# A change to a kernel

A Trainium2 kernel in raw Bass. Each change is traced through the code before it is run; then its result is given, and at the end why.

## The inputs

From the reference program:

~~~python
D_MODEL = 1024
BATCH = 1
SEQ = 256
DEPTH = 2
D_SSD = D_MODEL
SSD_HEADDIM = 64
SSD_HEADS = D_SSD // SSD_HEADDIM
SSD_GROUPS = 4
HEADS_PER_GROUP = SSD_HEADS // SSD_GROUPS
SSD_STATE = 128
CHUNK = 128
CONV_WIDTH = 3
CONV_XBC = D_SSD + 2 * SSD_GROUPS * SSD_STATE
D_SC = D_MODEL
SC_GROUPS = 16
D_MIX = D_SSD + D_SC
D_FF = ((8 * D_MODEL // 3 + 255) // 256) * 256
RMS_EPS = 1e-5
DT_MIN = 1e-3
DT_MAX = 1e-1
IN_COLS = D_SSD + CONV_XBC + 2 * SSD_HEADS + 3 * D_SC
SPLIT_POINTS = (D_SSD,
                D_SSD + CONV_XBC,
                D_SSD + CONV_XBC + SSD_HEADS,
                D_SSD + CONV_XBC + 2 * SSD_HEADS,
                D_SSD + CONV_XBC + 2 * SSD_HEADS + D_SC,
                D_SSD + CONV_XBC + 2 * SSD_HEADS + 2 * D_SC)
_first_inputs = first_inputs
_narrow_inputs = first_inputs
HEAD_DIM = 64
POOL_WIDTH = D_MODEL // 4
POOL_WINDOWS = (2, 4, 8, 16)
N_POOL_GROUPS = len(POOL_WINDOWS)
CONV_WIDTH_2 = (3 * D_MODEL) // 8
TOP_K = 2
def setup_inputs(seed=0):
    out = dict(first_inputs(seed))
    for name, value in second_inputs(seed + 1).items():
        if name != "x":
            out[name + "_2"] = value
    return out
def setup_inputs(seed=0):
    import zlib
    import numpy as np
    out = dict(_drawn_inputs(seed))
    spreads = {}
    factors = {'ada_b_2': 8.0,
     'mix_norm_g_2': 8.0,
     'ffn_norm_g_2': 8.0,
     'pool_w_2': 4.392,
     'pool_scale_2': 8.0,
     'conv_w_2': 6.397,
     'conv_b_2': 64.0,
     'conv_ln_g_2': 51.566,
     'conv_ln_b_2': 64.0,
     'sgu_ln_g_2': 8.0,
     'sgu_ln_b_2': 8.0,
     'sgu_w_2': 2.691,
     'sgu_b_2': 8.0,
     'ffn_w_gate_2': 2.953,
     'ffn_w_up_2': 2.68,
     'ffn_w_down_2': 2.701,
     'router_w_2': 4.314,
     'router_b_2': 59.905,
     'moe_w_gate_2': 4.295,
     'moe_w_up_2': 3.96,
     'moe_w_down_2': 3.96}
    for name, (base, spread) in spreads.items():
        noise = np.random.default_rng([zlib.crc32(name.encode()), seed]).standard_normal(out[name].shape)
        drawn = base * np.exp(spread * noise) if base else spread * noise
        out[name] = __import__('jax').numpy.asarray(drawn.astype(out[name].dtype))
    for name, factor in factors.items():
        out[name] = (out[name] * factor).astype(out[name].dtype)
    return out
~~~

## The kernel

This version passes the check below. Parts that the changes do not touch are left out, as marked.

~~~python
from contextlib import ExitStack
import numpy as np
import concourse.bass as bass
from concourse import mybir
F32, F32R = mybir.dt.float32, mybir.dt.float32r
ACT, ALU = mybir.ActivationFunctionType, mybir.AluOpType
AX = mybir.AxisListType
P = 128
T = 256
D = 1024
KB = D // P
DEPTH = 2
HALF = T // 2
HEADS = 16
XBC = 16
NFF = 2816 // P
NEXP = 8
NFE = 3584 // P
GW = 512
GROUPS = NFE * P // GW
GU = 12 * GROUPS
CAP = P
MORE = 3
TAPS = 31
CB = 3
UW = KB * P
SLOTS = 6
PAIRS = SLOTS // 2
LEAD = 4
ADA = DEPTH * 48
DENSE = DEPTH * (48 + 16 + 3 * NFF) + DEPTH * (14 + 8) + 3 * NFF
UNITS = DENSE + NEXP * GU
EPS1, EPS2 = 1e-5, 1e-6
COLS = {}
def _columns():
    at = 0
    def add(name, width):
        nonlocal at
        COLS[name] = (at, width)
        at += width
# ... lines 41 to 54 left out
NCOLS = _columns()
def build(nc, w_hbm, ada_hbm, x_hbm, par_hbm, out_hbm):
    with ExitStack() as ctx:
        def sb(name, shape, dt=F32):
            return ctx.enter_context(nc.sbuf_tensor(name, shape, dt))
        def sem(name):
            return ctx.enter_context(nc.semaphore(name))
# ... lines 62 to 73 left out
        mod = sb("mod", [P, ADA])
# ... lines 75 to 83 left out
        bank = [ctx.enter_context(nc.psum_tensor(f"bank{b}", [P, 2, T], F32)) for b in range(8)]
        def cols(name):
            a, width = COLS[name]
            return par[:, a:a + width]
        def col(name, k=0, width=1):
            a = COLS[name][0] + k
            return par[:, a:a + width]
        def spreader(rows, k):
            a = COLS["ident"][0] + k
            return par[0:rows, a:a + 1].to_broadcast([rows, P])
# ... lines 94 to 98 left out
        def halves(a, n):
            return a.rearrange("p a t -> p (a t)").rearrange("p (k t) -> p k t", k=n)
        xgh, xgl = halves(mhi[:, 0:4, :], KB), halves(mlo[:, 0:4, :], KB)
        hth, htl = halves(mhi[:, 4:6, :], 4), halves(mlo[:, 4:6, :], 4)
        place = halves(mhi[:, 6:7, :], 2)
        xth, xtl = halves(nhi[:, :, :], 2), halves(nlo[:, :, :], 2)
        wplace, wplace_t, yg = halves(work[:, 0:1, :], 2), work[:, 1, :], halves(work[:, 2:6, :], 2)
# ... lines 106 to 112 left out
        PADW = T + 32
# ... lines 114 to 138 left out
            def __init__(self, u, n, j, i=0):
                self.cu, self.cn, self.cj, self.i = u, n, j, i
                self.u, self.n, self.j = u + 6 * i, n + 4 * i, j + 2 * i
                self.slot, self.bank, self.par = u % SLOTS, bank[4 + n % 4], j % 2
            def ahead(self, k):
                return At(self.cu + k, self.cn, self.cj, self.i)
        class Chain:
            def __init__(self, eng, name):
                self.eng, self.sem, self.n, self.i, self.step = eng, sem(name), 0, 0, 0
            def mark(self, ins):
                ins.then_inc(self.sem, 1)
                self.n += 1
            def wait(self):
                self.eng.wait_ge(self.sem, self.n + self.step * self.i)
            def link(self, ins):
                self.mark(ins)
                self.wait()
        XBC_ORDER = [8, 9, 10, 11, 12, 13, 14, 15, 0, 1, 2, 3, 4, 5, 6, 7]
# ... lines 157 to 159 left out
        def walk(eng, split, do, chain=None):
            u = n = j = m = 0
            def unit(kind, at, *args):
                split(at.ahead(LEAD))
                do[kind](at, *args)
            def one(kind, *args):
                nonlocal u, n
                unit(kind, At(u, n, 0), *args)
                u, n = u + 1, n + (kind != "mixdown")
            def ffn(kind, count, l, links):
                nonlocal u, n, j
                def pair(i):
                    for k in range(2):
                        a, b, c = u + 3 * k, n + 2 * k, j + k
                        unit(kind + "_gate", At(a, b, c, i), l)
                        unit(kind + "_up", At(a + 1, b + 1, c, i), l)
                        unit("down", At(a + 2, b + 2, c - 1, i), False, False)
                        do[kind + "_hid"](At(a + 2, b + 2, c, i), l)
# ... lines 178 to 263 left out
                    m += 1
                    ffn("d", NFF, l, 0)
                    do["residual"](u, 48 * l + 40)
            do["norm"](m, EPS2, "whole")
            m += 1
            assert u == DENSE, u
            def group(q, g, first):
                i, t = 14 * q + 2 * g, GROUPS * q + g
                for k in range(4):
                    unit("e_gate", At(u + k, 0, 0, i), k, t)
                for k in range(4):
                    unit("e_up", At(u + 4 + k, 0, 0, i), k, t)
                do["e_turn"](t)
                for k in range(4):
                    unit("e_down", At(u + 8 + k, 0, 0, i), k, t, first)
            do["route"](n)
            passes = eng.value_load(itab[0:1, 15:16], min_val=NEXP, max_val=NEXP + MORE)
            with eng.Fori(0, passes) as q:
                do["gather"](q)
                if do["peels"]:
                    group(q, 0, True)
                    with eng.Fori(1, GROUPS) as g:
                        group(q, g, False)
                else:
                    with eng.Fori(0, GROUPS) as g:
                        group(q, g, False)
                do["scatter"](q, u)
            do["experts_done"](passes)
            do["norm"](m, EPS2, "last")
        SPLIT_BEFORE = [0, 1, 2, 3, 4, 4, 5, 6, 7, 7]
        def gain(m, k):
            if m < 5:
                return col(("norm10", "norm20", "norm11", "norm21", "final1")[m], k)
            return col("final2", k) if m == 9 else modg[:, m - 5, k:k + 1]
        def shift(m, k):
            a = 48 * ((m - 5) // 2) + 24 * ((m - 5) % 2) + k
            return mod[:, a:a + 1]
        def nothing(*args):
            pass
        @block.sync
        def _(sp):
            def load(k, src):
                sp.dma_start(raw[:, 2 * k:2 * k + 2, :].rearrange("p a t -> p (a t)"), src).then_inc(loaded[k], 16)
            for k in range(PAIRS):
                load(k, w_hbm[k])
                sp.dma_start(adaring[:, k, :], ada_hbm[k]).then_inc(ada_in[k], 16)
            with sp.Fori(0, ADA // SLOTS - 1) as i:
                for k in range(PAIRS):
                    src = ada_hbm[PAIRS * i + (PAIRS + k)]
                    used = sp.snap(SLOTS * i + (2 * k + 2))
                    sp.wait_ge(s["ada_used"], used)
                    sp.dma_start(adaring[:, k, :], src).then_inc(ada_in[k], 16)
            pairs = DENSE // 2 + PAIRS
            turns = (pairs - PAIRS) // PAIRS
            with sp.Fori(0, turns) as i:
                for k in range(PAIRS):
                    src = w_hbm[PAIRS * i + (PAIRS + k)]
                    used = sp.snap(SLOTS * i + (2 * k + 2))
                    sp.wait_ge(s["lo_ready"], used)
                    load(k, src)
            for p in range(PAIRS * (turns + 1), pairs):
                sp.wait_ge(s["lo_ready"], 2 * (p - PAIRS) + 2)
                load(p % PAIRS, w_hbm[p])
            sp.wait_ge(s["tab_ready"], 1)
            passes = sp.value_load(itab[0:1, 15:16], min_val=NEXP, max_val=NEXP + MORE)
            with sp.Fori(0, passes) as q:
                own = sp.value_load(itab[0:1, bass.ds(q, 1)], min_val=0, max_val=NEXP - 1)
                following = sp.value_load(itab[0:1, bass.ds(q + 1, 1)], min_val=0, max_val=NEXP - 1)
                with sp.Fori(1, GU // SLOTS) as i:
                    for k in range(PAIRS):
                        src = w_hbm[own * (GU // 2) + (PAIRS * i + (DENSE // 2 + k))]
                        used = sp.snap(GU * q + (SLOTS * i + (DENSE - SLOTS + 2 * k + 2)))
                        sp.wait_ge(s["lo_ready"], used)
                        load((DENSE // 2 + k) % PAIRS, src)
                for k in range(PAIRS):
                    src = w_hbm[following * (GU // 2) + (DENSE // 2 + k)]
                    used = sp.snap(GU * q + (GU + DENSE - SLOTS + 2 * k + 2))
                    sp.wait_ge(s["lo_ready"], used)
                    load((DENSE // 2 + k) % PAIRS, src)
            sp.wait_ge(s["fin_ready"], KB)
            sp.dma_start(out_hbm, nf.rearrange("p k t -> p (k t)")).then_inc(s["out_stored"], 16)
            sp.wait_ge(s["out_stored"], 16)
        @block.tensor
        def _(pe):
            mm = nc.tensor.matmul
            fresh = [0]
            def three(out, slot, tile, xh, xl, start, stop):
                w = slice(tile * P, tile * P + P)
                mm(out, whi[:, slot, w], xh, start=start, stop=False, skip_group_check=True)
                mm(out, wlo[:, slot, w], xh, start=False, stop=False, skip_group_check=True)
                return mm(out, whi[:, slot, w], xl, start=False, stop=stop, skip_group_check=True)
            def up(at, *args):
                pe.wait_ge(s["lo_ready"], at.u + 1)
                if at.cn >= 4:
# ... lines 358 to 364 left out
                last.then_inc(s["unit_done"], 1)
            def down_tiles(at, xh, xl, first, final):
                for o in range(KB):
                    last = three(bank[o // 2][:, o % 2, :], at.slot, o, xh, xl, first and o % 2 == 0, final)
                last.then_inc(s["unit_done"], 1)
            def mixdown(at, order, b, first, final):
                pe.wait_ge(s["lo_ready"], at.u + 1)
                pe.wait_ge(s["mlo_ready"], order + (4 if first and order >= MIX2 else 1))
                down_tiles(at, mhi[:, b, :], mlo[:, b, :], first, final)
            def down(at, first, final):
                pe.wait_ge(s["lo_ready"], at.u + 1)
                pe.wait_ge(s["alo_ready"], at.j + 1)
                down_tiles(at, ahi[:, at.par, :], alo[:, at.par, :], first, final)
            def norm(m, eps, how):
                for k in range(KB):
                    if k % 2 == 0:
                        pe.wait_ge(s["sq_ready"], 4 * m + k // 2 + 1)
                    last = mm(bank[0][:, 0, :], cols("ones"), nf[:, k, :], start=k == 0, stop=k == KB - 1)
                last.then_inc(s["ssq_ready"], 1)
                if how in ("first", "split", "shift"):
                    fresh[0] = SPLIT_BEFORE[m] + 1
# ... lines 386 to 433 left out
            def ssd_out(l, j):
                it = 8 * l + j
                pe.wait_ge(s["xtok_ready"], it + 1)
                for r in range(2):
                    pe.wait_ge(s["prod_ready"], 2 * it + r + 1)
                    for c in range(2):
                        last = mm(bank[3][64 * r:64 * r + 64, 0, :], xtok[:, it % 2, c, 64 * r:64 * r + 64],
                                  prod[:, r, 2 * c:2 * c + 2, :].rearrange("p a b -> p (a b)"),
                                  start=c == 0, stop=c == 1)
                last.then_inc(s["y_ready"], 1)
            def group_norm(at, l):
                for g in range(4):
                    if g % 2 == 0:
                        pe.wait_ge(s["psum_free"], at.n - 3 + g // 2)
                    pe.wait_ge(s["ysq_ready"], 8 * l + 2 * g + 2)
                    b = bank[4 + (at.cn + g // 2) % 4]
                    for k in range(2):
                        last = mm(b[:, g % 2, :], cols("ones"), xs[:, 2 * g + k, :], start=k == 0, stop=k == 1)
                    last.then_inc(s["gssq_ready"], 1)
            def sums(at, count, src):
                pe.wait_ge(s["psum_free"], at.n - 3)
                if count % 2:
                    pe.wait_ge(s["psum_free"], at.n)
                else:
                    pe.wait_ge(s["conv_ready"], count // 2)
                for b in range(CB):
                    last = mm(at.bank[:, 0, :], cols("ones"), src[:, b, :], start=b == 0, stop=b == CB - 1)
                last.then_inc(s["sum_ready"], 1)
            def squares(at, count, src):
                pe.wait_ge(s["csq_ready"], count)
                for b in range(CB):
                    last = mm(at.bank[:, 1, :], cols("ones"), sq3[:, b, :], start=b == 0, stop=b == CB - 1)
                last.then_inc(s["cssq_ready"], 1)
            def sgu_turn(l):
                pe.wait_ge(s["vn_ready"], l + 1)
                for c in range(2):
                    out = bank[1 + c][:, :, :].rearrange("p a t -> p (a t)")
                    for b in range(CB):
                        last = nc.tensor.transpose(out[:, P * b:P * b + P], vv[:, b, HALF * c:HALF * c + HALF],
                                                   cols("ident"))
                    last.then_inc(s["vtp_ready"], 1)
# ... lines 475 to 485 left out
            def su(at, l, b):
                up(at)
                if b < 2:
                    pe.wait_ge(s["diff_ready"], 2 * l + b + 1)
                    mm(bank[(3, 0)[b]][:, 0, :], col(f"pw{l}", P * b, P), pl[:, 4 + b, 16:16 + T],
                       start=True, stop=True).then_inc(s["pool_ready"], 1)
            def wide(b):
                return bank[b][:, :, :].rearrange("p a t -> p (a t)")
            def route(n):
                pe.wait_ge(s["n_ready"], KB * 8)
                pe.wait_ge(s["psum_free"], n)
# ... lines 497 to 513 left out
                mm(o[:, 16:24], ones, sel[:, 0:8], start=True, stop=False)
                mm(o[:, 16:24], ones, sel[:, 8:16], start=False, stop=True).then_inc(s["count_ready"], 1)
                pe.wait_ge(s["xtl_ready"], 4)
                pe.wait_ge(s["tab_ready"], 1)
            def moved(out, xh, xl, slot, w, start, stop):
                mm(out, xh, whi[:, slot, w], start=start, stop=False, skip_group_check=True)
                mm(out, xh, wlo[:, slot, w], start=False, stop=False, skip_group_check=True)
                return mm(out, xl, whi[:, slot, w], start=False, stop=stop, skip_group_check=True)
            def gather(q):
                pe.wait_ge(s["hadd_ready"], q + 1)
                pe.wait_ge(s["place_ready"], 2 * q + 1)
                for x, b in ((xth, 2), (xtl, 4)):
                    for k in range(KB):
                        for c in range(2):
                            last = mm(wide(b + k // 4)[:, P * (k % 4):P * (k % 4) + P],
                                      x[:, c, P * k:P * k + P], place[:, c, :], start=c == 0, stop=c == 1)
                    last.then_inc(s["xg_ready"], 1)
                pe.wait_ge(s["place_ready"], 2 * q + 2)
                for c in range(2):
                    last = nc.tensor.transpose(wide(6)[:, HALF * c:HALF * c + HALF], wplace[:, c, :], cols("ident"))
                last.then_inc(s["wpt_ready"], 1)
                pe.wait_ge(s["xgh_ready"], q + 1)
                pe.wait_ge(s["xgl_ready"], q + 1)
                pe.wait_ge(s["wptv_ready"], q + 1)
            def e_hidden(at, k, b):
                pe.wait_ge(s["lo_ready"], at.u + 1)
                for kk in range(2):
                    x = 2 * k + kk
                    last = moved(wide(b), xgh[:, x, :], xgl[:, x, :], at.slot, slice(GW * kk, GW * kk + GW),
                                 x == 0, x == KB - 1)
                last.then_inc(s["unit_done"], 1)
            def e_gate(at, k, t):
                if k == 0:
                    pe.wait_ge(s["silu_ready"], 3 * NFF + t)
                e_hidden(at, k, 4)
            def e_up(at, k, t):
                if k == 0:
                    pe.wait_ge(s["hid_ready"], 2 * NFF + t)
                e_hidden(at, k, 5)
            def e_turn(t):
                pe.wait_ge(s["hid_ready"], 2 * NFF + 1 + t)
                for b in range(4):
                    last = nc.tensor.transpose(wide(6)[:, P * b:P * b + P], eh[:, b, :], cols("ident"))
                last.then_inc(s["ht_ready"], 1)
            def e_down(at, k, t, first):
                pe.wait_ge(s["lo_ready"], at.u + 1)
                if k == 0:
                    pe.wait_ge(s["alo_ready"], 3 * NFF + 1 + t)
                for b in range(2):
                    last = moved(wide(b), hth[:, k, :], htl[:, k, :], at.slot, slice(GW * b, GW * b + GW),
                                 first and k == 0, k == 3)
                last.then_inc(s["unit_done"], 1)
            def scatter(q, u):
                pe.wait_ge(s["yg_ready"], 2 * q + 2)
                for o in range(KB):
                    last = mm(bank[2 + o // 2][:, o % 2, :], yg[:, o // 4, P * (o % 4):P * (o % 4) + P],
                              wplace_t, start=True, stop=True)
                last.then_inc(s["ys_ready"], 1)
            pe.wait_ge(s["par_in"], 16)
            pe.sem_inc(s["ada_done"], 3)
            with pe.Fori(0, ADA // (3 * KB)) as i:
                for g in range(3):
# ... lines 576 to 580 left out
            walk(pe, nothing, {
                "norm": norm, "xbc": up, "dt": dt, "xbc_last": nothing, "sc_c": up, "sc_v": up, "sc_b": up,
                "z": up, "ssd_scores": ssd_scores, "ssd_out": ssd_out, "mixdown": mixdown,
                "group_norm": group_norm, "residual": nothing, "f_gate": up, "f_up": up, "f_hid": nothing,
                "d_gate": up, "d_up": up, "d_hid": nothing,
                "down": down, "sv": up, "cgate": up, "cval": up, "sums": sums, "squares": squares,
                "sgu_norm": nothing, "sgu_turn": sgu_turn, "sgu_mix": sgu_mix, "pool": up, "su": su,
                "conv_norm": nothing, "route": route, "gather": gather, "e_gate": e_gate, "e_up": e_up,
                "e_turn": e_turn, "e_down": e_down, "scatter": scatter, "experts_done": nothing, "peels": True})
        @block.scalar
        def _(act):
            A, copy = nc.scalar.activation, nc.scalar.copy
            act.dma_start(par[:, :], par_hbm).then_inc(s["par_in"], 16)
            act.dma_start(h[:, :, :].rearrange("p k t -> p (k t)"), x_hbm).then_inc(s["x_in"], 16)
            act.wait_ge(s["par_in"], 16)
            A(cond[:, :], cols("cond"), ACT.Silu).then_inc(s["cond_ready"], 1)
            def split(at):
                act.wait_ge(loaded[at.slot // 2], 16 * (at.cu // SLOTS) + 16 + 16 * at.i)
                if at.cu >= SLOTS:
                    act.wait_ge(s["unit_done"], at.u - (SLOTS - 1))
                copy(whi[:, at.slot, :], raw[:, at.slot, :]).then_inc(s["hi_ready"], 1)
            def norm(m, eps, how):
                for q in range(4):
# ... lines 604 to 611 left out
                if how in ("first", "split", "shift"):
                    for k in range(KB):
                        act.wait_ge(s["n_ready"], KB * SPLIT_BEFORE[m] + k + 1)
                        copy(nhi[:, k, :], nf[:, k, :]).then_inc(s["nhi_ready"], 1)
            def xbc(at, l, k, b):
                act.wait_ge(s["unit_done"], at.u + 1)
                if k >= 2:
                    act.wait_ge(s["xbc_ready"], 16 * l + k - 1)
                A(ring[:, k % 2, :], at.bank[:, 0, :], ACT.Identity, bias=col(f"xb{l}", b),
                  scale=col(f"xw{l}", 3 * b + 1)).then_inc(s["xlin_ready"], 1)
                if k:
                    xbc_silu(at.n, k - 1)
            def xbc_silu(done, k):
                act.wait_ge(s["psum_free"], done)
                A(area[:, XBC_ORDER[k], :], ring[:, k % 2, :], ACT.Silu).then_inc(s["xbc_ready"], 1)
            def xbc_last(n, l):
                xbc_silu(n, XBC - 1)
            def dt(l):
                act.wait_ge(s["dtv_ready"], 2 * l + 1)
                A(sml[:, 3, :], sml[:, 2, :], ACT.Exp).then_inc(s["dta_ready"], 1)
                A(sml[:, 7, 0:32], cols(f"alog{l}"), ACT.Exp).then_inc(s["dta_ready"], 1)
                act.wait_ge(s["dtv_ready"], 2 * l + 2)
                A(sml[:, 5, :], sml[:, 4, :], ACT.Ln).then_inc(s["dta_ready"], 1)
            def ssd_scores(l, j):
                it = 8 * l + j
                act.wait_ge(s["xtp_ready"], it + 1)
                copy(xtok[:, it % 2, :, :].rearrange("p c x -> p (c x)"),
                     bank[3][:, 1, :]).then_inc(s["xtok_ready"], 1)
                for r in range(2):
                    act.wait_ge(s["clamp_ready"], 2 * it + r + 1)
                    A(dec[:, r, :, :], dec[:, r, :, :], ACT.Exp).then_inc(s["dec_ready"], 1)
            def sc_v(at, l, j):
                act.wait_ge(s["psum_free"], at.n + 1)
                A(short_q, short_p, ACT.Copy, scale=col(f"sw{l}", 3 * j + 1)).then_inc(s["scq_ready"], 1)
            def sc_b(at, l, j):
                act.wait_ge(s["psum_free"], at.n + 1)
                copy(mhi[:, 8 + j, :], short_m[:, j % 2, :]).then_inc(s["mhi_ready"], 1)
            def z(at, l, j):
                act.wait_ge(s["unit_done"], at.u + 1)
                A(ring[:, j % 2, :], at.bank[:, 0, :], ACT.Silu).then_inc(s["zs_ready"], 1)
                act.wait_ge(s["psum_free"], at.n + 1)
                A(xs[:, j, :], y1[:, j, :], ACT.Square).then_inc(s["ysq_ready"], 1)
            def group_norm(at, l):
                for q in range(2):
                    act.wait_ge(s["psum_free"], at.n + q + 1)
                    A(work[:, 2 * q:2 * q + 2, :], work[:, 2 * q:2 * q + 2, :],
                      ACT.Sqrt).then_inc(s["groot_ready"], 1)
                for k in range(KB):
                    act.wait_ge(s["gy_ready"], 8 * l + k + 1)
                    copy(mhi[:, k, :], y1[:, k, :]).then_inc(s["mhi_ready"], 1)
            def f_lin(at, l, dst, b):
                act.wait_ge(s["unit_done"], at.u + 1)
                A(dst[:, at.par, :], at.bank[:, 0, :], ACT.Identity,
                  bias=par[:, bass.ds(b + COLS[f"fb{l}"][0], 1)],
                  scale=par[:, bass.ds(3 * b + (COLS[f"fw{l}"][0] + 1), 1)]).then_inc(s["flin_ready"], 1)
            def f_gate(at, l):
                f_lin(at, l, fg, at.j - NFF * l)
            def f_up(at, l):
                f_lin(at, l, fu, at.j + (NFF - NFF * l))
                act.wait_ge(s["psum_free"], at.n)
                A(fs[:, at.par, :], fg[:, at.par, :], ACT.Silu).then_inc(s["silu_ready"], 1)
            def f_hid(at, l):
                act.wait_ge(s["hid_ready"], at.j + 1)
                copy(ahi[:, at.par, :], fa[:, at.par, :]).then_inc(s["ahi_ready"], 1)
            def d_gate(at, l):
                act.wait_ge(s["unit_done"], at.u + 1)
                A(fs[:, at.par, :], at.bank[:, 0, :], ACT.Silu).then_inc(s["silu_ready"], 1)
            def d_hid(at, l):
                act.wait_ge(s["psum_free"], at.n)
                copy(ahi[:, at.par, :], fa[:, at.par, :]).then_inc(s["ahi_ready"], 1)
            def squares(at, count, src):
                for b in range(CB):
                    act.wait_ge(s["cen_ready"], CB * (count - 1) + b + 1)
                    last = A(sq3[:, b, :], src[:, b, :], ACT.Square)
                last.then_inc(s["csq_ready"], 1)
                act.wait_ge(s["psum_free"], at.n + 1)
                A(row1[:, :], row1[:, :], ACT.Sqrt).then_inc(s["croot_ready"], 1)
            def sgu_turn(l):
                for c in range(2):
                    act.wait_ge(s["vtp_ready"], 2 * l + c + 1)
                    copy(vtok[:, c, :], bank[1 + c][:, :, :].rearrange("p a t -> p (a t)")[:, 0:CB * P]
                         ).then_inc(s["vtok_ready"], 1)
            def cgate(at, l, b):
                act.wait_ge(s["unit_done"], at.u + 1)
                if b == 2:
                    act.wait_ge(s["psum_free"], at.n - 2)
                A(sgate[:, b % 2, :], at.bank[:, 0, :], ACT.Sigmoid).then_inc(s["gate_ready"], 1)
            def su(at, l, b):
                act.wait_ge(s["psum_free"], at.n + 1)
                copy(mhi[:, 5 + b, :], gated[:, b, :]).then_inc(s["mhi_ready"], 1)
                if b < 2:
                    act.wait_ge(s["poolv_ready"], 2 * l + b + 1)
                    copy(mhi[:, b, :], pmix[:, b, :]).then_inc(s["mhi_ready"], 1)
            def conv_norm(l):
                for b in range(CB):
                    act.wait_ge(s["cn_ready"], CB * l + b + 1)
                    A(cv[:, b, :], cv[:, b, :], ACT.Silu, bias=col(f"clb{l}", b)).then_inc(s["cs_ready"], 1)
                for b in range(CB):
                    act.wait_ge(s["cs_ready"], CB * l + b + 1)
                    copy(mhi[:, 2 + b, :], cv[:, b, :]).then_inc(s["mhi_ready"], 1)
            def wide(b):
                return bank[b][:, :, :].rearrange("p a t -> p (a t)")
            def route(n):
                for b in range(4):
                    act.wait_ge(s["xt_ready"], b + 1)
                    copy(xth[:, b // 2, GW * (b % 2):GW * (b % 2) + GW], wide(b)).then_inc(s["xth_ready"], 1)
                act.wait_ge(s["rsub_ready"], 2)
                A(sml[:, 3, 0:16], sml[:, 2, 0:16], ACT.Exp).then_inc(s["rexp_ready"], 1)
                act.wait_ge(s["tab_ready"], 1)
            def gather(q):
                act.wait_ge(s["xg_ready"], 2 * q + 1)
                for b in range(2):
                    last = copy(xgh[:, 4 * b:4 * b + 4, :].rearrange("p k t -> p (k t)"), wide(2 + b))
                last.then_inc(s["xgh_ready"], 1)
                act.wait_ge(s["wpt_ready"], q + 1)
                copy(wplace_t, bank[6][:, 0, :]).then_inc(s["wptv_ready"], 1)
            def e_gate(at, k, t):
                if k == 3:
                    act.wait_ge(s["unit_done"], at.u + 1)
                    A(es, wide(4), ACT.Silu).then_inc(s["silu_ready"], 1)
            def e_turn(t):
                act.wait_ge(s["ht_ready"], t + 1)
                copy(hth.rearrange("p k t -> p (k t)"), wide(6)).then_inc(s["ahi_ready"], 1)
            def scatter(q, u):
                act.wait_ge(s["unit_done"], GU * q + (u + GU))
                for b in range(2):
                    copy(yg[:, b, :], wide(b)).then_inc(s["yg_ready"], 1)
            walk(act, split, {
                "norm": norm, "xbc": xbc, "dt": dt, "xbc_last": xbc_last, "sc_c": nothing, "sc_v": sc_v,
                "sc_b": sc_b, "z": z, "ssd_scores": ssd_scores, "ssd_out": nothing, "mixdown": nothing,
                "group_norm": group_norm, "residual": nothing, "f_gate": f_gate, "f_up": f_up, "f_hid": f_hid,
                "d_gate": d_gate, "d_up": nothing, "d_hid": d_hid, "down": nothing, "sv": nothing, "cgate": cgate, "cval": nothing,
                "sums": nothing, "squares": squares, "sgu_norm": nothing, "sgu_turn": sgu_turn,
                "sgu_mix": nothing, "pool": nothing, "su": su, "conv_norm": conv_norm, "route": route,
                "gather": gather, "e_gate": e_gate, "e_up": nothing, "e_turn": e_turn, "e_down": nothing,
                "scatter": scatter, "experts_done": nothing, "peels": False})
        @block.vector
        def _(dve):
            TT, TS, STT, copy = (nc.vector.tensor_tensor, nc.vector.tensor_scalar,
                                 nc.vector.scalar_tensor_tensor, nc.vector.tensor_copy)
            MUL, ADD, SUB = ALU.mult, ALU.add, ALU.subtract
            ch = Chain(dve, "vchain")
            def split(at):
                dve.wait_ge(s["hi_ready"], at.u + 1)
                TT(wlo[:, at.slot, :], raw[:, at.slot, :], whi[:, at.slot, :].bitcast(F32),
                   SUB).then_inc(s["lo_ready"], 1)
            def rest(dst, src, hi, ready, count, done):
                dve.wait_ge(s[ready], count)
                TT(dst, src, hi.bitcast(F32), SUB).then_inc(s[done], 1)
            def mix_rest(order, b, src):
                rest(mlo[:, b, :], src, mhi[:, b, :], "mhi_ready", order + 1, "mlo_ready")
            def taps(dst, src, w):
                ch.link(STT(dst[:, 1:T], src[:, 0:T - 1], w(0), dst[:, 1:T], MUL, ADD))
                return STT(dst[:, 0:T - 1], src[:, 1:T], w(2), dst[:, 0:T - 1], MUL, ADD)
# ... lines 766 to 787 left out
            def norm_rest(m, k):
                rest(nlo[:, k, :], nf[:, k, :], nhi[:, k, :], "nhi_ready", KB * SPLIT_BEFORE[m] + k + 1, "nlo_ready")
            def xbc(at, l, k, b):
                dve.wait_ge(s["xlin_ready"], 16 * l + k + 1)
                taps(ring[:, k % 2, :], at.bank[:, 0, :],
                     lambda t: col(f"xw{l}", 3 * b + t)).then_inc(s["psum_free"], 1)
            def dt(l):
# ... lines 795 to 799 left out
                ch.link(ins)
                STT(nx, x, -1.0, x, MUL, ALU.min).then_inc(s["dtv_ready"], 1)
                dve.wait_ge(s["dta_ready"], 3 * l + 1)
                TS(u, e, 1.0, None, ADD).then_inc(s["dtv_ready"], 1)
# ... lines 804 to 816 left out
                TS(nF[:, :, :].rearrange("p c h -> p (c h)"), bank[1][:, 0, 0:64], -1.0, None,
                   MUL).then_inc(s["cumv_ready"], 1)
                copy(rowF[:, 0, :], bank[2][0:16, 0, :]).then_inc(s["cumv_ready"], 1)
                copy(rowF[:, 1, :], bank[3][0:16, 0, :]).then_inc(s["cumv_ready"], 1)
            def ssd_scores(l, j):
                g, it = j // 2, 8 * l + j
# ... lines 823 to 852 left out
            def ssd_out(l, j):
                it = 8 * l + j
                mix_rest(16 * l + j, 8 + j, short_m[:, j % 2, :])
                dve.wait_ge(s["y_ready"], it + 1)
                STT(y1[:, j, :], xs[:, j, :], col(f"skip{l}", j), bank[3][:, 0, :], MUL, ADD).then_inc(s["y1_ready"], 1)
            def sc_c(at, l, j):
                dve.wait_ge(s["unit_done"], at.u + 1)
                copy(short_c, at.bank[:, 0, :]).then_inc(s["psum_free"], 1)
            def sc_v(at, l, j):
                dve.wait_ge(s["unit_done"], at.u + 1)
                dve.wait_ge(s["psum_free"], at.n)
                TT(short_p, short_c, at.bank[:, 0, :], MUL).then_inc(s["psum_free"], 1)
            def sc_b(at, l, j):
                dve.wait_ge(s["scq_ready"], 8 * l + j + 1)
                ch.link(taps(short_q, short_p, lambda t: col(f"sw{l}", 3 * j + t)))
                dve.wait_ge(s["unit_done"], at.u + 1)
                TT(short_m[:, j % 2, :], short_q, at.bank[:, 0, :], MUL).then_inc(s["psum_free"], 1)
            def z(at, l, j):
                dve.wait_ge(s["zs_ready"], 8 * l + j + 1)
                if j == 0:
                    dve.wait_ge(s["y1_ready"], 8 * l + 8)
                TT(y1[:, j, :], y1[:, j, :], ring[:, j % 2, :], MUL).then_inc(s["psum_free"], 1)
# ... lines 875 to 900 left out
            def f_taps(at, l, dst, b):
                taps(dst[:, at.par, :], at.bank[:, 0, :],
                     lambda t: par[:, bass.ds(3 * b + (COLS[f"fw{l}"][0] + t), 1)]).then_inc(s["psum_free"], 1)
            def f_gate(at, l):
                dve.wait_ge(s["flin_ready"], 2 * at.j + 1)
                f_taps(at, l, fg, at.j - NFF * l)
            def f_up(at, l):
                dve.wait_ge(s["flin_ready"], 2 * at.j + 2)
                f_taps(at, l, fu, at.j + (NFF - NFF * l))
                dve.wait_ge(s["silu_ready"], at.j + 1)
                dve.wait_ge(s["psum_free"], at.n + 1)
                TT(fa[:, at.par, :], fs[:, at.par, :], fu[:, at.par, :], MUL).then_inc(s["hid_ready"], 1)
            def hid(at, l):
                rest(alo[:, at.par, :], fa[:, at.par, :], ahi[:, at.par, :], "ahi_ready", at.j + 1, "alo_ready")
            def d_up(at, l):
                dve.wait_ge(s["silu_ready"], at.j + 1)
                dve.wait_ge(s["unit_done"], at.u + 1)
                TT(fa[:, at.par, :], fs[:, at.par, :], at.bank[:, 0, :], MUL).then_inc(s["psum_free"], 2)
            def sv(at, l, b):
                if b == 0:
                    ch.link(nc.vector.memset(flat[:, 0:(CB + 1) * PADW], 0.0))
                dve.wait_ge(s["unit_done"], at.u + 1)
                copy(vv[:, b, :], at.bank[:, 0, :]).then_inc(s["psum_free"], 1)
            def squares(at, count, src):
                dve.wait_ge(s["sum_ready"], count)
                ch.link(TS(nmean, at.bank[:, 0, :], -1.0 / (CB * P), None, MUL))
                for b in range(CB):
                    TT(src[:, b, :], src[:, b, :], nmean, ADD).then_inc(s["cen_ready"], 1)
                dve.wait_ge(s["cssq_ready"], count)
                TS(row1[:, :], at.bank[:, 1, :], 1.0 / (CB * P), EPS2, MUL, ADD).then_inc(s["psum_free"], 1)
                dve.wait_ge(s["croot_ready"], count)
                ch.link(nc.vector.reciprocal(rstd[:, :], row1[:, :]))
            def sgu_norm(l):
                for b in range(CB):
                    last = STT(vv[:, b, :], vv[:, b, :], col(f"slg{l}", b), rstd[:, :], MUL, MUL)
                ch.link(last)
                for b in range(CB):
                    last = TS(vv[:, b, :], vv[:, b, :], col(f"slb{l}", b), None, ADD)
                last.then_inc(s["vn_ready"], 1)
# ... lines 940 to 953 left out
            def pool(at, l, b):
# ... lines 955 to 957 left out
                if b:
                    dve.wait_ge(s["diff_ready"], 2 * l + b)
                copy(x[:, w], at.bank[:, 0, :]).then_inc(s["psum_free"], 1)
                dve.wait_ge(s["psum_free"], at.n + 1)
                ch.link(TT(s2[:, 1:PADW], x[:, 0:PADW - 1], x[:, 1:PADW], ADD))
# ... lines 963 to 972 left out
            def su(at, l, b):
# ... lines 974 to 983 left out
                if b < 2:
                    dve.wait_ge(s["pool_ready"], 2 * l + b + 1)
                    TS(pmix[:, b, :], bank[(3, 0)[b]][:, 0, :], col(f"pscale{l}", b), None, MUL).then_inc(s["poolv_ready"], 1)
                    mix_rest(MIX2 + 8 * l + 2 * b + 1, b, pmix[:, b, :])
            def conv_norm(l):
                for b in range(CB):
                    STT(cv[:, b, :], cv[:, b, :], col(f"clg{l}", b), rstd[:, :], MUL, MUL).then_inc(s["cn_ready"], 1)
                for b in range(CB):
                    mix_rest(MIX2 + 8 * l + 5 + b, 2 + b, cv[:, b, :])
            def wide(b):
                return bank[b][:, :, :].rearrange("p a t -> p (a t)")
            def route(n):
                lg, sub, ex, gt, eq, rk = (sml[:, k, :] for k in (1, 2, 3, 8, 9, 10))
                comb, sel, tab = sml[:, 6, :], sml[:, 11, 0:16], sml[:, 4, :]
# ... lines 998 to 1000 left out
                def across(a):
                    return a.rearrange("p (e j) -> p e j", e=1).to_broadcast([P, NEXP, NEXP])
# ... lines 1003 to 1018 left out
                for b in range(4):
                    w = slice(GW * (b % 2), GW * (b % 2) + GW)
                    dve.wait_ge(s["xth_ready"], b + 1)
                    TT(xtl[:, b // 2, w], wide(b), xth[:, b // 2, w].bitcast(F32), SUB).then_inc(s["xtl_ready"], 1)
                dve.wait_ge(s["rexp_ready"], 1)
                dve.wait_ge(s["sel_ready"], 1)
# ... lines 1025 to 1045 left out
                ch.link(nc.vector.tensor_reduce(tab[:, 15:16], over, AX.X, ADD))
                ch.link(TS(tab[:, 15:16], tab[:, 15:16], float(NEXP), None, ADD))
                copy(itab[:, :], tab[:, 0:16]).then_inc(s["tab_ready"], 1)
                dve.wait_ge(s["xtl_ready"], 4)
                dve.wait_ge(s["tab_ready"], 1)
                nc.vector.memset(token[:, :], 0.0).then_inc(s["hadd_ready"], 1)
            def gather(q):
                e = dve.value_load(itab[0:1, bass.ds(q, 1)], min_val=0, max_val=NEXP - 1)
                off = col("offset", 0, 16)[:, bass.ds(q, 1)]
                for c in range(2):
                    pos = sml[:, 5, bass.ds(e + 8 * c, 1)]
                    ins = TS(place[:, c, :], cols("iota"), off, pos, ADD, ALU.is_equal)
                ins.then_inc(s["place_ready"], 1)
                dve.wait_ge(s["place_ready"], 2 * q + 1)
                for c in range(2):
                    ins = TS(wplace[:, c, :], place[:, c, :].bitcast(F32), sml[:, 6, bass.ds(e + 8 * c, 1)], None, MUL)
                ins.then_inc(s["place_ready"], 1)
                dve.wait_ge(s["xg_ready"], 2 * q + 2)
                for b in range(2):
                    last = copy(xgl[:, 4 * b:4 * b + 4, :].rearrange("p k t -> p (k t)"), wide(4 + b))
                last.then_inc(s["xgl_ready"], 1)
            def e_up(at, k, t):
                if k == 3:
                    dve.wait_ge(s["silu_ready"], 3 * NFF + 1 + t)
                    dve.wait_ge(s["unit_done"], at.u + 1)
                    TT(eh.rearrange("p k t -> p (k t)"), es, wide(5), MUL).then_inc(s["hid_ready"], 1)
            def e_turn(t):
                dve.wait_ge(s["ahi_ready"], 3 * NFF + 1 + t)
                TT(htl.rearrange("p k t -> p (k t)"), wide(6), hth.rearrange("p k t -> p (k t)").bitcast(F32),
                   SUB).then_inc(s["alo_ready"], 1)
            def scatter(q, u):
                dve.wait_ge(s["ys_ready"], q + 1)
                gate = 48 * (DEPTH - 1) + 40
                for k in range(KB):
                    last = STT(h[:, k, :], bank[2 + k // 2][:, k % 2, :], mod[:, gate + k:gate + k + 1],
                               h[:, k, :], MUL, ADD)
                last.then_inc(s["hadd_ready"], 1)
            def experts_done(passes):
                dve.wait_ge(s["hadd_ready"], passes + 1)
                nc.vector.memset(token[:, :], 0.0).then_inc(s["h_ready"], 4)
            dve.wait_ge(s["cond_ready"], 1)
# ... lines 1087 to 1110 left out
            walk(dve, split, {
                "norm": norm, "xbc": xbc, "dt": dt, "xbc_last": nothing, "sc_c": sc_c, "sc_v": sc_v,
                "sc_b": sc_b, "z": z, "ssd_scores": ssd_scores, "ssd_out": ssd_out, "mixdown": nothing,
                "group_norm": group_norm, "residual": residual, "f_gate": f_gate, "f_up": f_up, "f_hid": hid,
                "d_gate": nothing, "d_up": d_up, "d_hid": hid, "down": nothing, "sv": sv,
                "cgate": nothing, "cval": cval, "sums": nothing, "squares": squares,
                "sgu_norm": sgu_norm, "sgu_turn": nothing, "sgu_mix": nothing, "pool": pool, "su": su,
                "conv_norm": conv_norm, "route": route, "gather": gather, "e_gate": nothing, "e_up": e_up,
                "e_turn": e_turn, "e_down": nothing, "scatter": scatter, "experts_done": experts_done,
                "peels": False}, ch)
def _up(w):
    k, n = w.shape
    return w.reshape(k // P, P, n // P, P).transpose(2, 1, 0, 3).reshape(n // P, P, UW)
def _down(w):
    return w.reshape(-1, P, UW)
def _hidden(units, gate, up, down):
    g, u, d = _up(gate), _up(up), _down(down)
    for j in range(len(g)):
        units += [g[j], u[j]] + ([d[j - 1]] if j else [])
    units.append(d[-1])
def _stream(i):
    units = []
# ... lines 1133 to 1142 left out
    for l in range(DEPTH):
# ... lines 1144 to 1150 left out
        else:
            for e in range(NEXP):
                g, u = (i[name][0, e].reshape(4, 2, P, GROUPS, GW).transpose(3, 0, 2, 1, 4)
                        .reshape(GROUPS, 4, P, UW) for name in ("moe_w_gate_2", "moe_w_up_2"))
                d = _down(i["moe_w_down_2"][0, e]).reshape(GROUPS, 4, P, UW)
                for k in range(GROUPS):
                    units += [*g[k], *u[k], *d[k]]
    assert len(units) == UNITS
    out = np.empty((UNITS // 2, P, 2 * UW), np.float32)
    for n, a in enumerate(units):
        out[n // 2, :, UW * (n % 2):UW * (n % 2) + UW] = a
    return out
def _params(i):
    par = np.zeros((P, NCOLS), np.float32)
    def put(name, a, rows=P):
        at, width = COLS[name]
        par[0:rows, at:at + width] = a
    def feat(v):
        v = np.asarray(v)
        v = v.reshape(-1, v.shape[-1] // P, P)
        return v.transpose(2, 1, 0).reshape(P, -1)
    def all_rows(v):
        return np.broadcast_to(np.asarray(v).reshape(1, -1), (P, np.size(v)))
# ... lines 1174 to 1222 left out
def kernel(**inputs):
# ... lines 1224 to 1234 left out
    args = [nc.dram_tensor(name, a.shape, F32, kind="ExternalInput").ap() for name, a in arrays.items()]
    out = nc.dram_tensor("out_t", (P, KB * T), F32, kind="ExternalOutput").ap()
# ... lines 1237 to 1241 left out
~~~

## The check

Each version is built for the chip and then run in the instruction-level simulator with its race detector on. The run must end, and the outputs must be finite and agree with the reference within bounds. A version can fail by a data race, a semaphore race, a deadlock, NaN or inf, wrong values, a read of memory that it has not written, or a refusal by the build. The simulator fills memory that was never written with NaN and refuses most reads of bytes that still belong to an earlier tile.

## Change 1, to the kernel above

~~~diff
--- before.py
+++ after.py
@@ -267,27 +267,38 @@
             do["norm"](m, EPS2, "whole")
             m += 1
             assert u == DENSE, u
+            def part(kind, v, i, *args):
+                for k in range(4):
+                    unit(kind, At(v + k, 0, 0, i), k, *args)
             def group(q, g, first):
-                i, t = 14 * q + 2 * g, GROUPS * q + g
-                for k in range(4):
-                    unit("e_gate", At(u + k, 0, 0, i), k, t)
-                for k in range(4):
-                    unit("e_up", At(u + 4 + k, 0, 0, i), k, t)
-                do["e_turn"](t)
-                for k in range(4):
-                    unit("e_down", At(u + 8 + k, 0, 0, i), k, t, first)
+                i, t = 14 * q + 2 * (g - 1), GROUPS * q + g
+                part("e_gate", u + 8, i, t)
+                if first:
+                    do["banks_free"](q)
+                do["e_turn"](t - 1)
+                part("e_up", u + 12, i, t)
+                part("e_down", u + 16, i, t - 1, first)
             do["route"](n)
+            do["place"](0)
+            do["gather"](0)
+            do["turn_place"](0)
             passes = eng.value_load(itab[0:1, 15:16], min_val=NEXP, max_val=NEXP + MORE)
             with eng.Fori(0, passes) as q:
-                do["gather"](q)
+                part("e_gate", u, 14 * q, GROUPS * q)
+                part("e_up", u + 4, 14 * q, GROUPS * q)
+                do["place"](q + 1)
                 if do["peels"]:
-                    group(q, 0, True)
+                    group(q, 1, True)
+                    with eng.Fori(2, GROUPS) as g:
+                        group(q, g, False)
+                else:
                     with eng.Fori(1, GROUPS) as g:
                         group(q, g, False)
-                else:
-                    with eng.Fori(0, GROUPS) as g:
-                        group(q, g, False)
+                do["e_turn"](GROUPS * q + (GROUPS - 1))
+                do["gather"](q + 1)
+                part("e_down", u + GU - 4, 14 * q, GROUPS * q + (GROUPS - 1), False)
                 do["scatter"](q, u)
+                do["turn_place"](q + 1)
             do["experts_done"](passes)
             do["norm"](m, EPS2, "last")
         SPLIT_BEFORE = [0, 1, 2, 3, 4, 4, 5, 6, 7, 7]
@@ -528,13 +539,13 @@
                             last = mm(wide(b + k // 4)[:, P * (k % 4):P * (k % 4) + P],
                                       x[:, c, P * k:P * k + P], place[:, c, :], start=c == 0, stop=c == 1)
                     last.then_inc(s["xg_ready"], 1)
+            def turn_place(q):
                 pe.wait_ge(s["place_ready"], 2 * q + 2)
                 for c in range(2):
-                    last = nc.tensor.transpose(wide(6)[:, HALF * c:HALF * c + HALF], wplace[:, c, :], cols("ident"))
+                    last = nc.tensor.transpose(bank[0][:, 0, HALF * c:HALF * c + HALF], wplace[:, c, :], cols("ident"))
                 last.then_inc(s["wpt_ready"], 1)
                 pe.wait_ge(s["xgh_ready"], q + 1)
                 pe.wait_ge(s["xgl_ready"], q + 1)
-                pe.wait_ge(s["wptv_ready"], q + 1)
             def e_hidden(at, k, b):
                 pe.wait_ge(s["lo_ready"], at.u + 1)
                 for kk in range(2):
@@ -550,15 +561,18 @@
                 if k == 0:
                     pe.wait_ge(s["hid_ready"], 2 * NFF + t)
                 e_hidden(at, k, 5)
+            def banks_free(q):
+                pe.wait_ge(s["hadd_ready"], q + 1)
+                pe.wait_ge(s["wptv_ready"], q + 1)
             def e_turn(t):
-                pe.wait_ge(s["hid_ready"], 2 * NFF + 1 + t)
+                pe.wait_ge(s["hid_ready"], t + (2 * NFF + 1))
                 for b in range(4):
                     last = nc.tensor.transpose(wide(6)[:, P * b:P * b + P], eh[:, b, :], cols("ident"))
                 last.then_inc(s["ht_ready"], 1)
             def e_down(at, k, t, first):
                 pe.wait_ge(s["lo_ready"], at.u + 1)
                 if k == 0:
-                    pe.wait_ge(s["alo_ready"], 3 * NFF + 1 + t)
+                    pe.wait_ge(s["alo_ready"], t + (3 * NFF + 1))
                 for b in range(2):
                     last = moved(wide(b), hth[:, k, :], htl[:, k, :], at.slot, slice(GW * b, GW * b + GW),
                                  first and k == 0, k == 3)
@@ -566,7 +580,7 @@
             def scatter(q, u):
                 pe.wait_ge(s["yg_ready"], 2 * q + 2)
                 for o in range(KB):
-                    last = mm(bank[2 + o // 2][:, o % 2, :], yg[:, o // 4, P * (o % 4):P * (o % 4) + P],
+                    last = mm(bank[(2, 3, 6, 7)[o // 2]][:, o % 2, :], yg[:, o // 4, P * (o % 4):P * (o % 4) + P],
                               wplace_t, start=True, stop=True)
                 last.then_inc(s["ys_ready"], 1)
             pe.wait_ge(s["par_in"], 16)
@@ -585,7 +599,8 @@
                 "d_gate": up, "d_up": up, "d_hid": nothing,
                 "down": down, "sv": up, "cgate": up, "cval": up, "sums": sums, "squares": squares,
                 "sgu_norm": nothing, "sgu_turn": sgu_turn, "sgu_mix": sgu_mix, "pool": up, "su": su,
-                "conv_norm": nothing, "route": route, "gather": gather, "e_gate": e_gate, "e_up": e_up,
+                "conv_norm": nothing, "route": route, "place": nothing, "gather": gather,
+                "turn_place": turn_place, "e_gate": e_gate, "e_up": e_up, "banks_free": banks_free,
                 "e_turn": e_turn, "e_down": e_down, "scatter": scatter, "experts_done": nothing, "peels": True})
         @block.scalar
         def _(act):
@@ -723,11 +738,13 @@
                 for b in range(2):
                     last = copy(xgh[:, 4 * b:4 * b + 4, :].rearrange("p k t -> p (k t)"), wide(2 + b))
                 last.then_inc(s["xgh_ready"], 1)
+            def turn_place(q):
                 act.wait_ge(s["wpt_ready"], q + 1)
-                copy(wplace_t, bank[6][:, 0, :]).then_inc(s["wptv_ready"], 1)
+                copy(wplace_t, bank[0][:, 0, :]).then_inc(s["wptv_ready"], 1)
             def e_gate(at, k, t):
                 if k == 3:
                     act.wait_ge(s["unit_done"], at.u + 1)
+                    act.wait_ge(s["hid_ready"], t + 2 * NFF)
                     A(es, wide(4), ACT.Silu).then_inc(s["silu_ready"], 1)
             def e_turn(t):
                 act.wait_ge(s["ht_ready"], t + 1)
@@ -743,7 +760,8 @@
                 "d_gate": d_gate, "d_up": nothing, "d_hid": d_hid, "down": nothing, "sv": nothing, "cgate": cgate, "cval": nothing,
                 "sums": nothing, "squares": squares, "sgu_norm": nothing, "sgu_turn": sgu_turn,
                 "sgu_mix": nothing, "pool": nothing, "su": su, "conv_norm": conv_norm, "route": route,
-                "gather": gather, "e_gate": e_gate, "e_up": nothing, "e_turn": e_turn, "e_down": nothing,
+                "place": nothing, "gather": gather, "turn_place": turn_place, "e_gate": e_gate,
+                "e_up": nothing, "e_turn": e_turn, "e_down": nothing,
                 "scatter": scatter, "experts_done": nothing, "peels": False})
         @block.vector
         def _(dve):
@@ -1049,7 +1067,7 @@
                 dve.wait_ge(s["xtl_ready"], 4)
                 dve.wait_ge(s["tab_ready"], 1)
                 nc.vector.memset(token[:, :], 0.0).then_inc(s["hadd_ready"], 1)
-            def gather(q):
+            def place_tokens(q):
                 e = dve.value_load(itab[0:1, bass.ds(q, 1)], min_val=0, max_val=NEXP - 1)
                 off = col("offset", 0, 16)[:, bass.ds(q, 1)]
                 for c in range(2):
@@ -1060,6 +1078,7 @@
                 for c in range(2):
                     ins = TS(wplace[:, c, :], place[:, c, :].bitcast(F32), sml[:, 6, bass.ds(e + 8 * c, 1)], None, MUL)
                 ins.then_inc(s["place_ready"], 1)
+            def gather(q):
                 dve.wait_ge(s["xg_ready"], 2 * q + 2)
                 for b in range(2):
                     last = copy(xgl[:, 4 * b:4 * b + 4, :].rearrange("p k t -> p (k t)"), wide(4 + b))
@@ -1077,7 +1096,7 @@
                 dve.wait_ge(s["ys_ready"], q + 1)
                 gate = 48 * (DEPTH - 1) + 40
                 for k in range(KB):
-                    last = STT(h[:, k, :], bank[2 + k // 2][:, k % 2, :], mod[:, gate + k:gate + k + 1],
+                    last = STT(h[:, k, :], bank[(2, 3, 6, 7)[k // 2]][:, k % 2, :], mod[:, gate + k:gate + k + 1],
                                h[:, k, :], MUL, ADD)
                 last.then_inc(s["hadd_ready"], 1)
             def experts_done(passes):
@@ -1115,7 +1134,8 @@
                 "d_gate": nothing, "d_up": d_up, "d_hid": hid, "down": nothing, "sv": sv,
                 "cgate": nothing, "cval": cval, "sums": nothing, "squares": squares,
                 "sgu_norm": sgu_norm, "sgu_turn": nothing, "sgu_mix": nothing, "pool": pool, "su": su,
-                "conv_norm": conv_norm, "route": route, "gather": gather, "e_gate": nothing, "e_up": e_up,
+                "conv_norm": conv_norm, "route": route, "place": place_tokens, "gather": gather,
+                "turn_place": nothing, "e_gate": nothing, "e_up": e_up,
                 "e_turn": e_turn, "e_down": nothing, "scatter": scatter, "experts_done": experts_done,
                 "peels": False}, ch)
 def _up(w):
@@ -1154,7 +1174,8 @@
                         .reshape(GROUPS, 4, P, UW) for name in ("moe_w_gate_2", "moe_w_up_2"))
                 d = _down(i["moe_w_down_2"][0, e]).reshape(GROUPS, 4, P, UW)
                 for k in range(GROUPS):
-                    units += [*g[k], *u[k], *d[k]]
+                    units += [*g[k], *u[k]] + ([*d[k - 1]] if k else [])
+                units += [*d[-1]]
     assert len(units) == UNITS
     out = np.empty((UNITS // 2, P, 2 * UW), np.float32)
     for n, a in enumerate(units):
~~~

### Trace

1. Hunks in diff order.
- `walk`: adds `part`; `group` runs gate(g), turn(g-1), up(g), down(g-1); `place(0)`, `gather(0)`, `turn_place(0)` come before the loop; inside it, `place(q + 1)`, `gather(q + 1)` and `turn_place(q + 1)`.
- PE: `gather` is split; `turn_place` transposes `wplace` into bank 0 instead of bank 6 and drops the `wptv_ready` wait; `banks_free` is new (`hadd_ready`, `wptv_ready`); the sums in `e_turn` and `e_down` waits are reordered; `scatter` uses banks 2, 3, 6, 7.
- ACT: `turn_place` copies bank 0 to `wplace_t`; `e_gate` gains a `hid_ready` wait.
- DVE: `place_tokens` is split from `gather`; `scatter` reads banks 2, 3, 6, 7.
- Tables: new names `place`, `turn_place`, `banks_free`.
- `_stream`: expert units are ordered g0 u0 g1 u1 d0 ... g6 u6 d5 d6.

2. Unit numbers. GROUPS = 3584/512 = 7 and GU = 84. With `i = 14 * q + 2 * (g - 1)` and `self.u = u + 6 * i`, group g's gate starts at u + 84q + 12(g-1) + 8. For g = 1 that is u+8, up u+12, down u+16. For g = 6 it is u+68, u+72, u+76. The last down is `u + GU - 4` = u+80. Units 0 to 83 are each used once. The stream gives g0 at 0, u0 at 4, g1 at 8, u1 at 12, d0 at 16, and finally d6 at 80, so weights match. Shifts of 12 or 84 units are multiples of SLOTS = 6, so `slot = u % SLOTS` taken from `cu` stays right.

3. Name lookup. `do["banks_free"]` is reached only with `first` true, in `group(q, 1, True)` under `peels`. Only PE has `peels: True`, and PE's table holds the name. The other two engines never look it up. All three tables hold `place` and `turn_place`.

4. Can `place(1)` overwrite `wplace` while PE still transposes it? DVE reaches it after `e_up` of group 0, where `dve.wait_ge(s["unit_done"], at.u + 1)` needs unit u+7. PE issues that unit after `turn_place(0)`, and the Trainium skill, on TensorE, states that MATMULs start and complete in program order. `place` itself was read by PE `gather(0)`, and DVE's `gather(0)` waited for `xg_ready` 2. Both overwrites are ordered.

5. Bank 0 in the first pass. `turn_place(0)` writes it after `route`, whose end has `pe.wait_ge(s["xtl_ready"], 4)`; DVE's subtraction there follows `xth_ready`, so both readers of banks 0 to 3 are done. ACT copies bank 0 and raises `wptv_ready` to 1. The first `e_down` comes after `banks_free(0)`, which waits for `wptv_ready` 1 and `hadd_ready` 1. The latter comes from DVE's `memset(token...)` in `route`. The removed `wptv_ready` wait is thus covered there.

6. Banks 4 and 5. DVE's `gather(0)` reads `wide(4)` and `wide(5)`; PE `turn_place(0)` waits for `xgl_ready` 1 before `e_gate`. It also waits for `xgh_ready` 1, so xgh and xgl are complete. Ordered.

7. `es`, `eh` and bank 6 in the pipeline, NFF = 22. For t = 1, ACT writes `es` after `hid_ready` 1 + 44 = 45, which DVE raises after reading `es` for t = 0. DVE writes `eh` for t = 1 after `unit_done` for u+15+1, which PE issues after `e_turn(0)`. PE writes bank 4 for t = 1 after `silu_ready` 67, and bank 5 after `hid_ready` 45. The t = 1 turn in bank 6 follows `e_down(t=0)`, which waited for `alo_ready` 67 and so for both readers. ACT's write of `hth` waits for `ht_ready` 2, raised after the earlier down matmuls. No cycle in these: PE gate(1) needs silu(0), silu(1) needs hid(0), and hid(0) needs only units of group 0.

8. A lookahead question: does `split(at.ahead(LEAD))` block ACT before `e_turn`? At gate k = 3 it splits four units ahead and waits until the unit before the current one is done. That unit does not depend on the coming turn. The loop over g advances.

9. End of pass 0. After group 6, PE runs `e_turn(6)` and then `do["gather"](1)`. The hunk for PE `gather` begins at old line 528, new line 539, an offset of 11, which is exactly what the first hunk added. Nothing between them was altered, so `gather` still opens with `pe.wait_ge(s["hadd_ready"], q + 1)` and `pe.wait_ge(s["place_ready"], 2 * q + 1)`. With argument 1 they ask for `hadd_ready` >= 2 and `place_ready` >= 3. The latter is met by DVE's `place(1)`.

10. Who raises `hadd_ready` to 2? The printed increments are the memset in `route` (value 1) and the last STT of DVE `scatter(q)`. DVE `scatter(0)` is behind `dve.wait_ge(s["ys_ready"], 1)`. `ys_ready` comes only from PE `scatter(0)`, which the walk puts after `gather(1)` and the last `e_down`. PE is in `gather(1)`, waiting for a value that its own later instructions must cause.

11. Could another increment release it? `route` and `walk` are partly left out. The count of one plus one per pass fits `dve.wait_ge(s["hadd_ready"], passes + 1)` in `experts_done`, and the new `banks_free(q)` uses the same count for the same purpose. No printed line supplies an extra increment. In the old order the same `gather` wait was behind `scatter(q-1)`, so it could be met; the move to before `scatter(q)` with argument q + 1 breaks that.

12. State when stopped. DVE finishes `e_turn(6)` and waits in `gather(1)` for `xg_ready` 4; ACT waits there for `xg_ready` 3. PE raises neither. SP waits on `lo_ready`, which DVE no longer advances. Passes are at least NEXP = 8, so pass 0 is always run and the stall is not data dependent.

13. Remaining places. `scatter` uses the same tuple (2, 3, 6, 7) on PE and DVE. ACT rewrites `wplace_t` for pass 1 only after `wpt_ready` 2, which PE raises after its `scatter(0)`. The extra `place(passes)` reads `itab` at 8 to 11, inside its 16 columns, and SP already reads `q + 1`. The left-out lines of `route` prevent a full account of that bank's use, but `tab_ready` is waited for at its end.

14. Weighing. Units, stream order and the printed bank and buffer handovers of pass 0 are consistent, and no earlier race was found. The retained `hadd_ready` wait in PE `gather(q + 1)` needs `scatter(q)`, which lies behind it on the same queue. This cycle is certain on every schedule, at the end of the first pass. The forecast is a deadlock.

Verdict before the run: it deadlocks (chance of passing: 3 in 100).

### Result

The version deadlocked.

~~~text
DeadlockException: Deadlock detected!
simulate(): machine quiescent with 9 timeline(s) still parked — deadlock:
  Core 0: DVE waits for PE, PE waits for DVE.
  The program has branches, so an instruction said to be still to come may never run.
  Core 0: DVE is stuck at I-12315 (TensorCopy, kernel.py:1084): xg_ready (Sem176) is 2 and must be >= 4. PE I-7081 (Matmult, kernel.py:539) would add 1, but comes 16 instructions after I-12438, where PE is stuck; 1 more instruction would add to it.
  Core 0: PE is stuck at I-12438 (FusedRegOps, just before kernel.py:539): hadd_ready (Sem184) is 1 and must be >= 2. DVE I-12341 (TensorScalarPtr, kernel.py:1099) would add 1, but comes 17 instructions after I-12315, where DVE is stuck.
  Core 0: PL is stuck at I-12374 (EventSemaphore): barrier_Pool_Activation_PE_DVE_SP_gather (Sem96) is 0 and must be >= 4. DVE I-12369 (Drain, just after kernel.py:791) would add 1, but comes 34 instructions after I-12315, where DVE is stuck; 3 more instructions would add to it.
  Core 0: SP is stuck at I-12390 (FusedRegOps, just before kernel.py:317): lo_ready (Sem107) is 454 and must be >= 456. DVE I-12144 (TensorTensor, kernel.py:774) adds 1 on each pass of its loop, and DVE is stuck in that loop at I-12315; 23 more instr
~~~

## Trying a fix

Steps 9 and 10 found this fault: PE waits at I-12438 for `hadd_ready` 2 while DVE waits at I-12315 for `xg_ready` 4. The wait is redundant now: `banks_free(q)` already covers `gather(q + 1)`, and the `tab_ready` and `xtl_ready` waits of `route` cover `gather(0)`.

~~~diff
--- before.py
+++ after.py
@@ -532,5 +532,4 @@
                 return mm(out, xl, whi[:, slot, w], start=False, stop=stop, skip_group_check=True)
             def gather(q):
-                pe.wait_ge(s["hadd_ready"], q + 1)
                 pe.wait_ge(s["place_ready"], 2 * q + 1)
                 for x, b in ((xth, 2), (xtl, 4)):
~~~

PE can now gather before `scatter(q)`. Banks 2 and 3 were released by `banks_free(q)`, banks 4 and 5 by the last turn's `hid_ready`. ACT reads banks 2 and 3 before its `yg_ready` copies, so `scatter(q)` cannot overwrite them early. The risk is what the stall hid: later passes, the extra gather after the last pass, and bank 0 in the final norm, whose safety likely rests on left-out ACT lines. A pass is probable. Chance of passing: 88 in 100.

The patched version passed the check.

The run confirms that the stall is gone and that nothing behind it fails the check, in the simulator only, since the patched version was not run on a chip. The patch cures the fault and gives up no overlap: the early `gather(q + 1)` stays. `gather(0)` is covered as said for the printed lines; what `route` does with banks 4 and 5 is partly left out. No other printed place needs mending.

## Why change 1 failed

A wait may not depend, directly or through another engine's waits, on an instruction that comes after it on its own engine. Here DVE raises `hadd_ready` to 2 only after `ys_ready` 1, which PE raises behind its own wait; this comes from the code. Before the change `gather(q)` followed `scatter(q-1)`, so its wait could be met, and it protected banks 2 to 5, which `scatter` used then, from being overwritten while DVE still read them. A chip would hang too (not run); the Trainium skill, in its hang guide, names unsatisfiable semaphore waits as a cause.

The trace in hindsight. The forecast was right, and by the real cause. Steps 9 to 11 decided it. The printed kernel shows the opening of `gather`; step 9 inferred from the hunk offsets that the change leaves it as it was, and the message and the patched version confirm that line.

Step 8 is false in "waits until the unit before the current one is done". With u as the current unit, `at.ahead(LEAD)` gives u + 4, and the wait is `at.u - (SLOTS - 1)`, so `unit_done` >= u - 1: it asks only for units through u - 2. Its conclusion stands.

The result settles step 11's doubt about another increment: `hadd_ready` is 1. Step 12's SP remark also fits: DENSE + GU = 370 + 84 = 454, against 456 wanted. Step 5 rests partly on left-out lines of `route`.

To carry over. When software pipelining moves a call with argument q + 1 ahead of another stage of pass q, recompute every wait inside the moved body and find each increment's place in both engines' streams. If an older wait already protects the buffers, check that it also precedes the moved call.
